# A change to a kernel

A Trainium2 kernel in raw Bass. Each change is traced through the code before it is run; then its result is given, and at the end why.

## The inputs

From the reference program:

~~~python
D_MODEL = 2048
BATCH = 1
SEQ = 256
DEPTH = 1
DEC_BATCH = 8
DEC_SEQ = 8
PAST_LEN = 256
PAGE_SIZE = 128
HEAD_DIM = 128
N_HEADS = 8
N_KV = 2
HPG = N_HEADS // N_KV
ATTN_DIM = N_HEADS * HEAD_DIM
KV_DIM = N_KV * HEAD_DIM
MIX_DIM = D_MODEL
CONV_DIM = MIX_DIM - ATTN_DIM
CONV_WIDTH = 3
CMP_BLOCK = 32
CMP_STRIDE = 16
CMP_HID = 2 * HEAD_DIM
SEL_BLOCK = 64
TOP_N = 8
WINDOW = 512
Q_BLOCK = 64
N_BUCKETS = 32
MAX_DIST = 128
N_KEYS = 128
N_EXPERTS = N_KEYS * N_KEYS
PEER_HEADS = 8
PEER_TOPK = 16
PEER_DK = 256
PEER_CHUNK = 128
PLE_DIM = 256
N_SLOTS = 4
N_BRANCH = 3
IN_COLS = ATTN_DIM + 6 * KV_DIM + N_BRANCH * N_HEADS + 3 * CONV_DIM
SPLITS = [ATTN_DIM, ATTN_DIM + 6 * KV_DIM, ATTN_DIM + 6 * KV_DIM + N_BRANCH * N_HEADS]
EPS = 1e-6
NEG = -1e30
FORCE = 1e4
kernel_name = "hybrid_nsa_shortconv_peer_step"
~~~

The reference program's inputs, by name, type and shape:

~~~text
x_prompt: float32 [1, 256, 2048]
x_sample: float32 [8, 8, 2048]
p_prompt: float32 [1, 1, 256, 256]
p_sample: float32 [1, 8, 8, 256]
cache_kv: float32 [1, 20, 128, 4, 2, 128]
state_win: float32 [1, 8, 256, 2, 2, 128]
state_conv: float32 [1, 8, 2, 1024]
page_table: int32 [8, 2]
rel_bias: float32 [32, 8]
norm1: float32 [1, 2048]
w_in: float32 [1, 2048, 5656]
qk_gain: float32 [1, 4, 128]
cmp_pe: float32 [1, 2, 32, 128]
cmp_w1: float32 [1, 2, 4096, 256]
cmp_w2: float32 [1, 2, 256, 128]
conv_w: float32 [1, 3, 1024]
conv_b: float32 [1, 1024]
out_gain: float32 [1, 2048]
w_out: float32 [1, 2048, 2048]
norm2: float32 [1, 2048]
peer_wq: float32 [1, 2048, 2048]
peer_keys: float32 [1, 2, 128, 128]
peer_u: float32 [1, 16384, 2048]
peer_v: float32 [1, 16384, 2048]
norm3: float32 [1, 2048]
ple_gate: float32 [1, 2048, 2048]
ple_proj: float32 [1, 256, 2048]
~~~

## The kernel

This version passes the check below. Parts that the changes do not touch are left out, as marked.

~~~python
import math
from contextlib import ExitStack
import numpy as np
import concourse.bass as bass
from concourse import mybir
D = 2048
KC = D // 128
NP, NB, NT = 256, 8, 8
PAST, PAGE = 256, 128
HD, NH, NG = 128, 8, 2
HPG = NH // NG
ATT = NH * HD
# ... lines 13 to 15 left out
GATES = 3 * NH
BLK, STRIDE, HID = 32, 16, 256
NWIN = PAST // STRIDE - 1
SEQS = (1 + NB) * NG
PH, PK, NKEY = 8, 16, 128
PLE = 256
EPS, NEG = 1e-6, -1e30
ROWS = (128, 128, NB * NT)
TOK = sum(ROWS)
NBUCKET, MAXDIST = 32, 128
DMAX = PAST + NT - 1
NBIAS = DMAX + 128
C_ID = 0
C_IOTA = C_ID + 128
C_PAIR = C_IOTA + PK * PK
# ... lines 31 to 33 left out
C_OH = C_VM + 1
NCST = C_OH + NBIAS
# ... lines 36 to 57 left out
def build(nc, I, O):
    fp32, i32, u32 = mybir.dt.float32, mybir.dt.int32, mybir.dt.uint32
    ALU, ACT, AX = mybir.AluOpType, mybir.ActivationFunctionType, mybir.AxisListType
    ctx = ExitStack()
    PITCH = 53200
    arena = ctx.enter_context(nc.sbuf_tensor("arena", [128, PITCH], fp32))
    bank = [ctx.enter_context(nc.psum_tensor(f"bank{i}", [128, 512], fp32)) for i in range(8)]
    bias_dram = nc.dram_tensor("bias_rows", (NH, 128, NBIAS), fp32, kind="Internal").ap()
    def sem(name):
        return ctx.enter_context(nc.semaphore(name))
    def buf(off, *dims):
        n = math.prod(dims)
        assert off + n <= PITCH
        a = arena[:, off:off + n]
        if len(dims) == 1:
            return a
        names = "abcde"[:len(dims)]
        return a.rearrange(f"p ({' '.join(names)}) -> p {' '.join(names)}",
                           **{x: d for x, d in zip(names[1:], dims[1:])})
    def rep(ap, *dims):
        return bass.AP(ap.tensor, ap.offset, [list(ap.ap[0])] + [list(d) for d in dims])
    T0 = 0
    W0 = T0 + KC * 384
    Z0 = W0 + 4 * 8 * 512
    ZC0 = Z0 + 3 * 2560
    X0 = ZC0 + 9 * 1024
    K0 = X0 + 3 * 1024
    xT = buf(T0, KC, 384)
    ring = [buf(W0 + s * 4096, 8, 512) for s in range(4)]
    z = buf(Z0, 3, 2560)
    h = buf(Z0, 3, D)
    n_tok = buf(Z0 + 3 * D, 3, D)
# ... lines 90 to 93 left out
    ident = cst[:, C_ID:C_ID + 128]
    gT = buf(K0 + NCST, 4, KC)
    qg = buf(K0 + NCST + 64, 4, HD)
    gate = buf(K0 + NCST + 576, 3, GATES)
# ... lines 98 to 102 left out
    stats = buf(S0, 256)
# ... lines 104 to 135 left out
    sv = buf(K0 + NCST + 2960 + 512, 16, PK)
    si = buf(K0 + NCST + 2960 + 768, 16, PK)
    fv = buf(K0 + NCST + 2960 + 1024, PH, PK)
    fi = buf(K0 + NCST + 2960 + 1152, PH, PK)
    fh = buf(K0 + NCST + 2960 + 1280, PH, PK)
    fl = buf(K0 + NCST + 2960 + 1408, PH, PK)
    e0 = buf(K0 + NCST + 2960 + 1536, PH, PK)
    e1 = buf(K0 + NCST + 2960 + 1664, PH, PK)
    wgt = buf(K0 + NCST + 2960 + 1792, 3, 128)
    idx = buf(K0 + NCST + 2960 + 2176, 3, 128).bitcast(i32)
    score = buf(T0, 3, D)
    cand = buf(Z0 + 6 * D, PH, PK, PK)
    scr = buf(Z0 + 7 * D, PH, PK, PK)
# ... lines 149 to 157 stand in the diff
    bias_mm, bias_sb, bias_out, bias_in = map(sem, ("bias_mm", "bias_sb", "bias_out", "bias_in"))
    w_in = [sem(f"w_in{s}") for s in range(4)]
    w_used, mm_done, mm_ev = map(sem, ("w_used", "mm_done", "mm_ev"))
    gate_ready = sem("gate_ready")
    u_ready, shift_a, shift_b, out_done = map(sem, ("u_ready", "shift_a", "shift_b", "out_done"))
    qkv_ready, vn_in = sem("qkv_ready"), sem("vn_in")
    w1_in, w2_in, pe_in_s, page_s, page_used = sem("w1_in"), sem("w2_in"), sem("pe_in"), [sem("page_in0"), sem("page_in1")], sem("page_used")
    raw_ready, cmp_mm, hid_ready, kc_mm, kc_ready, kcT_mm, cmp_done = map(sem, (
        "raw_ready", "cmp_mm", "hid_ready", "kc_mm", "kc_ready", "kcT_mm", "cmp_done"))
    s_mm, biased, exp_done, p_scaled, pt_mm, pt_ev, o_mm, o_ev = map(sem, (
        "s_mm", "biased", "exp_done", "p_scaled", "pt_mm", "pt_ev", "o_mm", "o_ev"))
    past_in, gs_mm = [sem("past_in0"), sem("past_in1")], sem("gs_mm")
    attT_mm, attT_ev = sem("attT_mm"), sem("attT_ev")
    merged, dup_in, n2_ready = sem("merged"), sem("dup_in"), sem("n2_ready")
    h_ready = sem("h_ready")
    keys_s, keys_mm, keys_ev, sc_mm, sc_ev, qT_done = map(sem, ("keys_in", "keys_mm", "keys_ev", "sc_mm", "sc_ev", "qT_done"))
    e_in, e_out, idx_ready = sem("e_in"), sem("e_out"), sem("idx_ready")
    idx_set, u_used, v_used = sem("idx_set"), sem("u_used"), sem("v_used")
    u_in = [sem(f"u_in{j}") for j in range(4)]
    v_in = [sem(f"v_in{j}") for j in range(4)]
# ... lines 178 to 187 stand in the diff
        "wq": I["peer_wq"][0].rearrange("(k p) n -> p k n", p=128),
        "gate": I["ple_gate"][0].rearrange("(k p) n -> p k n", p=128),
    }
    xp = I["x_prompt"][0].rearrange("(t p) d -> t p d", p=128)
    xs = I["x_sample"].rearrange("b t d -> (b t) d")
    cache = I["cache_kv"][0].rearrange("n p s g d -> n p (s g d)")
    swin = I["state_win"][0].rearrange("b (a p) s g d -> b p a (s g d)", p=128)
    kv_p = O[2][0].rearrange("b (t p) s g d -> (b t) p (s g d)", p=128)
    win_p = O[3][0].rearrange("b (t p) s g d -> (b t) p (s g d)", p=128)
    kv_s = O[5][0].rearrange("b t s g d -> (b t) (s g d)")
    win_s = O[6][0].rearrange("b t s g d -> b t (s g d)")
    block = ctx.enter_context(nc.Block())
    @block.sync
    def _(sp):
        def tiles_of(src_p, src_s, dst, s):
            for t in range(2):
                sp.dma_start(dst[:, t, :], src_p[t]).then_inc(s, 16)
            sp.dma_start(dst[0:64, 2, :], src_s).then_inc(s, 16)
        sp.dma_start(cst, I["cst"]).then_inc(cst_in, 16)
        tiles_of(xp, xs, h, x_in)
        for i, name in enumerate(("norm1", "norm2", "norm3", "out_gain")):
            with nc.allow_non_contiguous_dma(reason="a gain by channel"):
                sp.dma_start(gT[:, i, :], I[name][0].rearrange("(k p) -> p k", p=128)).then_inc(small_in, 16)
        sp.dma_start(tab[0:NBUCKET, :], I["rel_bias"]).then_inc(small_in, 16)
        sp.dma_start(pages[0:1, :], I["page_table"].rearrange("(o b) n -> o (b n)", o=1)).then_inc(small_in, 16)
        sp.dma_start(qg, bass.AP(I["qk_gain"].tensor, 0, [[0, 128], [HD, 4], [1, HD]])).then_inc(small_in, 16)
        sp.dma_start(cw[:, 0:3, :], bass.AP(I["conv_w"].tensor, 0, [[0, 128], [CONV, 3], [1, CONV]])).then_inc(cw_in, 16)
        sp.dma_start(cw[:, 3, :], bass.AP(I["conv_b"].tensor, 0, [[0, 128], [1, CONV]])).then_inc(cw_in, 16)
        def fill(f, src, n=512):
            sp.wait_ge(w_used, f + 1)
            sp.dma_start(ring[f % 4][:, :, 0:n], src).then_inc(w_in[f % 4], 16)
        for blk, c0 in enumerate(w_in_cols):
# ... lines 220 to 222 left out
        sp.dma_start(win_s[:, 0:PAST - NT, :], I["state_win"][0].rearrange("b t s g d -> b t (s g d)")[:, NT:, :])\
          .then_inc(out_done, 16)
        sp.wait_ge(bias_sb, 1)
        sp.dma_start(bias_dram, rep(bias_row[0:NH, :], [0, 128], [1, NBIAS])).then_inc(bias_out, 16)
        sp.wait_ge(bias_out, 16)
        bt = bias_dram.tensor
        sp.dma_start(bias_p, bass.AP(bt, DMAX - 128, [[NBIAS - 1, 128], [128 * NBIAS, NH], [1, 256]])).then_inc(bias_in, 16)
        for r in range(2 * NH):
            sp.dma_start(bias_s[NT * r:NT * r + NT, :],
                         bass.AP(bt, (r % NH) * 128 * NBIAS + DMAX - PAST, [[NBIAS - 1, NT], [1, DMAX + 1]])).then_inc(bias_in, 16)
        sp.wait_ge(u_ready, 1)
        sp.dma_start(O[4][0, 0], cu[126:128, 1, :]).then_inc(out_done, 16)
        for w in range(2):
            sp.dma_start(O[7][0][:, w, :], cu[NT - 2 + w:64:NT, 2, :]).then_inc(out_done, 16)
        for d, dst in ((1, sh1), (2, sh2)):
            for t in range(3):
                sp.dma_start(dst[d:ROWS[t], t, :], cu[0:ROWS[t] - d, t, :]).then_inc(shift_a, 16)
            sp.dma_start(dst[0:d, 1, :], cu[128 - d:128, 0, :]).then_inc(shift_a, 16)
# ... lines 241 to 246 left out
        for t in range(2):
            sp.dma_start(kv_p[t], z[:, t, 1024:2048]).then_inc(out_done, 16)
            sp.dma_start(win_p[t], z[:, t, 2048:2560]).then_inc(out_done, 16)
        sp.dma_start(kv_s, z[0:64, 2, 1024:2048]).then_inc(out_done, 16)
        for b in range(NB):
            sp.dma_start(win_s[b, PAST - NT:PAST, :], z[b * NT:b * NT + NT, 2, 2048:2560]).then_inc(out_done, 16)
            for i, c0 in enumerate((1792, 2304)):
                sp.dma_start(vn[0:NT, b, i, :], z[b * NT:b * NT + NT, 2, c0:c0 + 256]).then_inc(vn_in, 16)
# ... lines 255 to 257 left out
        for kind in range(2):
# ... lines 259 to 261 left out
            sp.dma_start(w1, I["cmp_w1"][0, kind].rearrange("(m d) h -> d m h", d=HD)).then_inc(w1_in, 16)
            sp.dma_start(w2, I["cmp_w2"][0, kind].rearrange("(a p) h -> p a h", p=128)).then_inc(w2_in, 16)
            sp.dma_start(pe_in[0:BLK, :], I["cmp_pe"][0, kind]).then_inc(pe_in_s, 16)
# ... lines 265 to 281 left out
                sp.dma_start(buf(W0 + 5120 + (((s % 2) * 2 + bb) * 2 + 1) * 1024, 2, 512), swin[b]).then_inc(past_in[s % 2], 16)
        sp.wait_ge(merged, 1)
        tiles_of(xp, xs, h, x_in)
        for blk in range(4):
            for half in range(2):
                fill(2 * (N_OUT + blk) + half, w_view["out"][:, 8 * half:8 * half + 8, 512 * blk:512 * blk + 512])
        sp.dma_start(g2, bass.AP(I["norm2"].tensor, 0, [[0, 128], [1, D]])).then_inc(dup_in, 16)
        sp.dma_start(keys_in, I["peer_keys"][0].rearrange("a n k -> n a k")).then_inc(keys_s, 16)
        sp.wait_ge(h_ready, 1)
        sp.dma_start(h[64:128, 2, :], h[0:64, 2, :]).then_inc(dup_in, 16)
# ... lines 292 to 313 stand in the diff
        def gathers(k, par):
            pool.wait_ge(idx_set, k + 1)
            for j in range(4):
                pool.wait_ge(u_used, 4 * k + j + 1)
                pool.sem_inc(slot_seen, 1)
                pool.indirect_dma_start(u_row[j], None, I["peer_u"][0],
                                        bass.IndirectOffsetOnAxis(idx4[:, par, j:j + 1], 0)).then_inc(u_in[j], 16)
            for j in range(4):
                pool.wait_ge(v_used, 4 * k + j + 1)
# ... lines 323 to 336 stand in the diff
        roots = [0]
        def root(src, dst):
            roots[0] += 1
            act.wait_ge(v_ready, roots[0])
            act.activation(dst, src, ACT.Sqrt).then_inc(root_ready, 1)
        tcount = [0]
        def odd_transposes(n, put):
            for c in range(1, n, 2):
                act.wait_ge(t_mm, tcount[0] + c + 1)
                put(act, c).then_inc(t_ev[1], 1)
            tcount[0] += n
# ... lines 348 to 350 left out
        def z_out(n, wait, dst):
# ... lines 352 to 355 left out
        for part, region in enumerate((bg, cu, sh1)):
# ... lines 357 to 374 left out
        for kind in range(2):
            if kind:
                act.wait_ge(cmp_mm, 2)
            act.activation(raw[:, 0:NG, :], qkT[:, 8 + 2 * kind:10 + 2 * kind, 0:256], ACT.Copy).then_inc(raw_ready, 1)
            def raw_out(e, c):
                dst = raw[:, 2 + 2 * c:4 + 2 * c, :].rearrange("p g (a x) -> p a g x", a=2)
# ... lines 381 to 383 left out
            for hb in range(2):
                act.wait_ge(cmp_mm, 2 * kind + hb + 1)
                act.activation(pecol[:, hb:hb + 1], bank[hb][:, SEQS * NWIN:SEQS * NWIN + 1], ACT.Copy).then_inc(e_out, 1)
                act.wait_ge(e_out, 2 * kind + hb + 1)
# ... lines 388 to 396 left out
        def prompt_pt(u):
# ... lines 398 to 405 left out
            act.activation(pT[0:nc_, u % 2, 512:640], bank[2 + u % 2][0:nc_, 128:256], ACT.Copy).then_inc(pt_ev, 1)
        def prompt_o(u):
            t, hh = u // NH, u % NH
            act.wait_ge(o_mm, u + 1)
            act.activation(att[:, t, hh * HD:hh * HD + HD], bank[6 + u % 2][:, 0:HD], ACT.Copy).then_inc(o_ev, 1)
# ... lines 411 to 422 left out
        for s in range(4):
# ... lines 424 to 430 left out
            act.activation(pT[0:NWIN, 0, 768:896], bank[5][0:NWIN, 256:384], ACT.Copy).then_inc(pt_ev, 1)
# ... lines 432 to 436 left out
        for i in range(2):
            act.wait_ge(attT_mm, i + 1)
            act.activation(att[0:64, 2, 512 * i:512 * i + 512], bank[i][0:64, :], ACT.Copy).then_inc(attT_ev, 1)
        root(stats[:, 120:126], stats[:, 126:132])
        odd_transposes(KC, lambda e, c: e.activation(xT[:, c, 0:TOK], bank[7][:, 0:TOK], ACT.Copy, scale=gT[:, 3, c:c + 1]))
        root(stats[:, 136:139], stats[:, 139:142])
        odd_transposes(KC, lambda e, c: e.activation(xT[:, c, :], bank[7][:, 0:384], ACT.Copy))
        for blk in range(4):
            act.wait_ge(mm_done, N_WQ + blk + 1)
            for sub in range(4):
                ins = act.activation(qT[:, 4 * blk + sub, :], bank[4 * (blk % 2) + sub][:, 0:384], ACT.Copy)
            ins.then_inc(qT_done, 1)
        act.wait_ge(keys_mm, 1)
        act.activation(keysT, bank[0][:, 0:256].rearrange("p (a b) -> p a b", a=2), ACT.Copy).then_inc(keys_ev, 1)
        for t in range(3):
# ... lines 452 to 480 stand in the diff
        def step(ins):
            steps[0] += 1
            ins.then_inc(dve_step, 1)
            dve.wait_ge(dve_step, steps[0])
        roots = [0]
        def inv_rms(ss, v, y, t, width):
            step(dve.tensor_scalar(v, ss, 1.0 / width, EPS, ALU.mult, ALU.add))
            dve.sem_inc(v_ready, 1)
            roots[0] += 1
            dve.wait_ge(root_ready, roots[0])
            step(dve.reciprocal(y, y))
            step(dve.tensor_tensor(t, y, y, ALU.mult))
            step(dve.tensor_tensor(t, t, v, ALU.mult))
            step(dve.tensor_scalar(t, t, -0.5, 1.5, ALU.mult, ALU.add))
            step(dve.tensor_tensor(y, y, t, ALU.mult))
        tcount = [0]
        def even_transposes(n, put):
            for c in range(0, n, 2):
                dve.wait_ge(t_mm, tcount[0] + c + 1)
                put(dve, c).then_inc(t_ev[0], 1)
            tcount[0] += n
        def squares(src, junk, acc):
            return dve.tensor_tensor_reduce(out=junk, in0=src, in1=src, scale=1.0, scalar=0.0,
                                            op0=ALU.mult, op1=ALU.add, accum_out=acc)
# ... lines 505 to 513 left out
        ins.then_inc(hn_ready, 1)
# ... lines 515 to 525 left out
        dve.sem_inc(u_ready, 1)
# ... lines 527 to 563 left out
        dve.sem_inc(qkv_ready, 1)
# ... lines 565 to 571 left out
        for kind in range(2):
# ... lines 573 to 581 left out
            dve.sem_inc(raw_ready, 1)
# ... lines 583 to 607 left out
        dve.sem_inc(cmp_done, 1)
        step(dve.tensor_reduce(gs, g24, AX.X, ALU.add))
        def bias_max(u, par, parts):
# ... lines 611 to 616 left out
            dve.sem_inc(biased, 1)
        def weigh(u, par, parts, gates_, mask):
# ... lines 619 to 626 left out
            dve.sem_inc(p_scaled, 1)
        def prompt_parts(u):
# ... lines 629 to 632 left out
            c0 = BLK - 1 if t else BLK - 1 + 128
# ... lines 634 to 668 left out
        ins.then_inc(hn_ready, 1)
        even_transposes(KC, lambda e, c: e.tensor_scalar(xT[:, c, 0:TOK], bank[6][:, 0:TOK], gT[:, 3, c:c + 1], None, ALU.mult))
        dve.wait_ge(x_in, 96)
        for blk in range(4):
# ... lines 673 to 677 left out
        step(dve.memset(stats[:, 136:139], 0.0))
        dve.wait_ge(mm_ev, 2 + 16)
        dve.sem_inc(h_ready, 1)
        dve.wait_ge(dup_in, 32)
        for t in range(3):
            ins = squares(h[:, t, :], n_tok[:, t, :], stats[:, 136 + t:137 + t])
        step(ins)
        inv_rms(stats[:, 136:139], stats[:, 136:139], stats[:, 139:142], stats[:, 160:163], D)
        for t in range(3):
            ins = dve.scalar_tensor_tensor(out=n_tok[:, t, :], in0=h[:, t, :], scalar=stats[:, 139 + t:140 + t],
                                           in1=g2, op0=ALU.mult, op1=ALU.mult)
# ... lines 689 to 749 stand in the diff
                ins = dve.tensor_tensor_reduce(out=u_row[j], in0=u_row[j], in1=n_tok[:, t, :], scale=1.0, scalar=0.0,
                                               op0=ALU.mult, op1=ALU.add, accum_out=a4[:, par, j:j + 1])
# ... lines 752 to 757 stand in the diff
            for j in range(4):
                src = ident if t < 2 else cst[:, C_PAIR:C_PAIR + 64]
                ins = dve.tensor_scalar(diag[:, par, j, 0:(128 if t < 2 else 64)], src, w4[:, par, j:j + 1], None, ALU.mult)
            ins.then_inc(diag_ready, 1)
        def add_peer(t):
            dve.wait_ge(peer_mm, t + 1)
# ... lines 764 to 808 stand in the diff
        pe.sem_inc(w_used, 4)
        runs = [0]
        evs = [0, 0]
        def transposes(n, src_of):
            for c in range(n):
                par = c % 2
                if evs[par] >= 1:
                    pe.wait_ge(t_ev[par], evs[par])
                for dst, src, rows in src_of(c):
                    ins = pe.transpose(bank[6 + par][0:src.shape[1], dst:dst + rows], src, ident[0:rows, 0:rows])
                ins.then_inc(t_mm, 1)
                evs[par] += 1
        def tok_tiles(src, rows=ROWS):
            return lambda c: [(128 * t, src(t, c)[0:rows[t], :], rows[t]) for t in range(3)]
# ... lines 823 to 827 left out
        pe.wait_ge(hn_ready, 1)
# ... lines 829 to 832 left out
        def product(n, done, f, par, width=512):
            pe.wait_ge(mm_ev, done)
            for half in range(2):
                slot = (2 * par + half) % 4
                pe.wait_ge(w_in[slot], f)
# ... lines 838 to 842 left out
        def blocks(first, count):
            with pe.Fori(0, count // 2) as i:
                for par in range(2):
                    product(None, i * 2 + (first + par + 1), i * 16 + (8 * first + 16), par)
                    pe.wait_ge(w_used, i * 4 + (4 + 2 * (first + par + 1)))
                    pe.sem_inc(mm_done, 1)
        blocks(0, 6)
        blocks(6, 4)
        for n in (10, 11):
            product(None, n + 1, 16 * (n // 2) + 16, n % 2, 512 if n == 10 else GATES)
            pe.wait_ge(w_used, 4 + 2 * (n + 1))
            pe.sem_inc(mm_done, 1)
# ... lines 855 to 858 left out
        for kind in range(2):
            def page_blocks(b):
                return [(128 * (2 * a + g), page_in[:, b % 2, a, g * HD:g * HD + HD], 128) for a in range(2) for g in range(2)]
            for b in range(NB):
# ... lines 863 to 869 left out
                pe.wait_ge(t_mm, sum(evs))
                pe.sem_inc(page_used, 1)
# ... lines 872 to 922 left out
        def values(u):
# ... lines 924 to 933 left out
            pe.transpose(bank[2 + par][0:ncmp, 128:256], pb[:, par, 512:512 + ncmp], ident).then_inc(pt_mm, 1)
# ... lines 935 to 951 left out
        for s in range(4):
# ... lines 953 to 980 left out
            pe.transpose(bank[5][0:NWIN, 256:384], pb[:, 0, 528:528 + NWIN], ident).then_inc(pt_mm, 1)
# ... lines 982 to 1004 left out
        pe.wait_ge(hn_ready, 2)
        pe.sem_inc(merged, 1)
# ... lines 1007 to 1010 left out
        pe.wait_ge(hn_ready, 3)
# ... lines 1012 to 1014 left out
        for blk in range(4):
# ... lines 1016 to 1018 left out
            for half in range(2):
                slot = (2 * blk + half) % 4
                pe.wait_ge(w_in[slot], 16 * (n // 2) + 16)
# ... lines 1022 to 1027 left out
            pe.sem_inc(mm_done, 1)
        pe.wait_ge(qT_done, 4)
        pe.wait_ge(keys_s, 16)
        for a in range(2):
            ins = pe.transpose(bank[0][:, 128 * a:128 * a + 128], keys_in[:, a, :], ident)
        ins.then_inc(keys_mm, 1)
        pe.wait_ge(keys_ev, 1)
        for t in range(3):
            for q in range(4):
                if t == 2:
                    pe.wait_ge(sc_ev, q + 1)
                for j in range(4):
                    c = 4 * q + j
                    ins = pe.matmul(bank[4 * (t % 2) + q][:, 128 * j:128 * j + 128], qT[:, c, 128 * t:128 * t + 128],
# ... lines 1042 to 1047 stand in the diff
            for j in range(4):
                pe.wait_ge(v_in[j], (k + 1) * 16)
                for q in range(4):
# ... lines 1051 to 1092 stand in the diff
    ctx.close()
_INS = ["x_prompt", "x_sample", "p_prompt", "p_sample", "cache_kv", "state_win", "state_conv", "page_table", "rel_bias",
        "norm1", "w_in", "qk_gain", "cmp_pe", "cmp_w1", "cmp_w2", "conv_w", "conv_b", "out_gain", "w_out", "norm2",
        "peer_wq", "peer_keys", "peer_u", "peer_v", "norm3", "ple_gate", "ple_proj"]
_OUTS = [(1, NP, D), (NB, NT, D), (1, 1, NP, 4, NG, HD), (1, 1, NP, 2, NG, HD), (1, 1, 2, CONV),
         (1, NB, NT, 4, NG, HD), (1, NB, PAST, 2, NG, HD), (1, NB, 2, CONV)]
def kernel(**inputs):
    import concourse.bacc as bacc
    from concourse.bass_utils import run_bass_kernel_spmd
    nc = bacc.Bacc("TRN2", target_bir_lowering=False, num_devices=1)
    arrays, ins = {}, {}
# ... lines 1104 to 1106 left out
        ins[name] = nc.dram_tensor(f"in_{name}", a.shape, mybir.dt.from_np(a.dtype), kind="ExternalInput").ap()
    arrays["in_cst"] = shape_constants()
    ins["cst"] = nc.dram_tensor("in_cst", (128, NCST), mybir.dt.float32, kind="ExternalInput").ap()
# ... lines 1110 to 1113 left out
~~~

## The check

Each version is built for the chip and then run in the instruction-level simulator with its race detector on. The run must end, and the outputs must be finite and agree with the reference within bounds. A version can fail by a data race, a semaphore race, a deadlock, NaN or inf, wrong values, a read of memory that it has not written, or a refusal by the build. The simulator fills memory that was never written with NaN and refuses most reads of bytes that still belong to an earlier tile.

## Change 1, to the kernel above

~~~diff
--- before.py
+++ after.py
@@ -149,9 +149,13 @@
     u_row = [buf(W0 + j * D, D) for j in range(4)]
     v_row = [buf(W0 + (4 + j) * D, D) for j in range(4)]
     ple_w = buf(Z0 + 6 * D, 2, D)
-    p_in = buf(K0 + NCST + 3984, 3, PLE)
-    pleT = buf(K0 + NCST + 3984 + 768, 2, TOK)
-    sig = buf(K0 + NCST + 912, 2, 3, 512)
+    p_in = buf(K0 + NCST + 5520, 3, PLE)
+    pleT = buf(K0 + NCST + 6288, 2, TOK)
+    sig = buf(K0 + NCST + 912, 2, 512)
+    hT = buf(T0, KC, 256)
+    hT_s = buf(T0, KC, 64)
+    gate_w = [n_tok[:, 0, :], n_tok[:, 1, :], buf(T0 + KC * 256, D)]
+    gate_w = [g.rearrange("p (k n) -> p k n", k=4) for g in gate_w]
     x_in, cst_in, small_in, cw_in, dve_step, hn_ready = map(sem, ("x_in", "cst_in", "small_in", "cw_in", "dve_step", "hn_ready"))
     v_ready, root_ready = sem("v_ready"), sem("root_ready")
     t_mm, t_ev = sem("t_mm"), [sem("t_ev_dve"), sem("t_ev_act")]
@@ -178,10 +182,20 @@
     dots, gelu_done, diag_ready, peer_mm = map(sem, ("dots", "gelu_done", "diag_ready", "peer_mm"))
     ple_in, pleT_mm, pleT_ev, ple_mm, sig_ready, y_ready = map(sem, ("ple_in", "pleT_mm", "pleT_ev", "ple_mm", "sig_ready", "y_ready"))
     loop_step, slot_seen = sem("loop_step"), sem("slot_seen")
+    h_seen = sem("h_seen")
+    gw_in = [sem(f"gate_w_in{j}") for j in range(3)]
+    gw_used, p_in_s, hT_mm, hT_ev, gate_mm = map(sem, ("gate_w_used", "p_in", "hT_mm", "hT_ev", "gate_mm"))
     N_Z, N_OUT, N_WQ, N_GATE = 0, 12, 16, 20
     w_in_cols = [QKV + GATES + 512 * i for i in range(6)] + [512 * i for i in range(5)] + [QKV]
     TBLOCKS = [HD * i for i in range(NH)] + [1024, 1152, 1280, 1408, 1536, 1664, 2048, 2176]
     GROUPS = (PH * PK // 4, PH * PK // 4, PH * PK // 8)
+    LAST = GROUPS[0] + GROUPS[1]
+    PICKING = 16
+    def gate_quarters(i):
+        if i < 4:
+            return []
+        b, j = divmod(i - 4, 3)
+        return [4 * b + q for q in ((0,), (1,), (2, 3))[j]]
     w_view = {
         "in": I["w_in"][0].rearrange("(k p) n -> p k n", p=128),
         "out": I["w_out"][0].rearrange("(k p) n -> p k n", p=128),
@@ -292,22 +306,36 @@
         for blk in range(4):
             for half in range(2):
                 fill(2 * (N_WQ + blk) + half, w_view["wq"][:, 8 * half:8 * half + 8, 512 * blk:512 * blk + 512])
+        tiles_of(I["p_prompt"][0, 0].rearrange("(t p) d -> t p d", p=128),
+                 I["p_sample"][0].rearrange("b t d -> (b t) d"), p_in, p_in_s)
         sp.wait_ge(idx_ready, 3)
         sp.dma_start(ple_w, I["ple_proj"][0].rearrange("(k p) n -> p k n", p=128)).then_inc(ple_in, 16)
-        sp.wait_ge(h_ready, 2)
-        tiles_of(I["p_prompt"][0, 0].rearrange("(t p) d -> t p d", p=128),
-                 I["p_sample"][0].rearrange("b t d -> (b t) d"), p_in, ple_in)
+        sp.wait_ge(u_used, 4 + 4 * LAST)
+        yp = O[0][0].rearrange("(t p) d -> t p d", p=128)
+        ys = O[1].rearrange("b t d -> (b t) d")
+        def y_out(b):
+            sp.wait_ge(y_ready, b + 1)
+            cols = slice(512 * b, 512 * b + 512)
+            for t in range(2):
+                sp.dma_start(yp[t][:, cols], h[:, t, cols]).then_inc(out_done, 16)
+        for q in range(16):
+            if q >= 3:
+                sp.wait_ge(gw_used, q - 2)
+            sp.dma_start(gate_w[q % 3], w_view["gate"][:, 4 * (q % 4):4 * (q % 4) + 4, 512 * (q // 4):512 * (q // 4) + 512])\
+              .then_inc(gw_in[q % 3], 16)
+            if q >= 8 and q % 4 == 0:
+                y_out(q // 4 - 2)
+        y_out(2)
+        sp.wait_ge(u_used, 4 + 4 * (LAST + GROUPS[2]))
+        sp.wait_ge(v_used, 4 + 4 * (LAST + GROUPS[2]))
         for blk in range(4):
             for half in range(2):
                 fill(2 * (N_GATE + blk) + half, w_view["gate"][:, 8 * half:8 * half + 8, 512 * blk:512 * blk + 512])
-        yp = O[0][0].rearrange("(t p) d -> t p d", p=128)
-        ys = O[1].rearrange("b t d -> (b t) d")
+        y_out(3)
         for blk in range(4):
-            sp.wait_ge(y_ready, blk + 1)
+            sp.wait_ge(y_ready, 4 + blk + 1)
             cols = slice(512 * blk, 512 * blk + 512)
-            for t in range(3):
-                dst = yp[t][:, cols] if t < 2 else ys[:, cols]
-                sp.dma_start(dst, h[0:ROWS[t], t, cols]).then_inc(out_done, 16)
+            sp.dma_start(ys[:, cols], h[0:64, 2, cols]).then_inc(out_done, 16)
         sp.wait_ge(out_done, 16 * (1 + 3 + 5 + NB + 12))
     @block.gpsimd
     def _(pool):
@@ -323,14 +351,9 @@
                 pool.sem_inc(slot_seen, 1)
                 pool.indirect_dma_start(v_row[j], None, I["peer_v"][0],
                                         bass.IndirectOffsetOnAxis(idx4[:, par, j:j + 1], 0)).then_inc(v_in[j], 16)
-        base = 0
-        for t in range(3):
-            gathers(base, 0)
-            with pool.Fori(0, (GROUPS[t] - 2) // 2) as i:
-                for jj in range(2):
-                    gathers(i * 2 + (base + 1 + jj), (1 + jj) % 2)
-            gathers(base + GROUPS[t] - 1, 1)
-            base += GROUPS[t]
+        with pool.Fori(0, sum(GROUPS) // 2) as i:
+            for par in range(2):
+                gathers(i * 2 + par, par)
     @block.scalar
     def _(act):
         act.sem_inc(mm_ev, 2)
@@ -452,29 +475,58 @@
             for q in range(4):
                 act.wait_ge(sc_mm, 4 * t + q + 1)
                 act.activation(score[:, t, 512 * q:512 * q + 512], bank[4 * (t % 2) + q][:, :], ACT.Copy).then_inc(sc_ev, 1)
-        for t in range(3):
+        act.wait_ge(pleT_mm, 1)
+        for c in range(2):
+            ins = act.activation(pleT[:, c, :], bank[c][:, 0:TOK], ACT.Copy)
+        ins.then_inc(pleT_ev, 1)
+        def pick_exp(t):
             act.wait_ge(e_in, t + 1)
             act.activation(fv, fv, ACT.Exp).then_inc(e_out, 1)
+        def gate_sigmoid(b):
+            act.wait_ge(gate_mm, b + 1)
+            if b:
+                act.wait_ge(y_ready, b)
+            for t in range(2):
+                ins = act.activation(sig[:, t, :], bank[4 + t][:, :], ACT.Sigmoid, scale=stats[:, 147 + t:148 + t])
+            ins.then_inc(sig_ready, 1)
         def gelu(k, par):
             act.wait_ge(dots, k + 1)
             act.activation(w4[:, par, :], a4[:, par, :], ACT.Gelu_apprx_tanh).then_inc(gelu_done, 1)
-        base = 0
-        for t in range(3):
-            gelu(base, 0)
-            with act.Fori(0, (GROUPS[t] - 2) // 2) as i:
-                for jj in range(2):
-                    gelu(i * 2 + (base + 1 + jj), (1 + jj) % 2)
-            gelu(base + GROUPS[t] - 1, 1)
-            base += GROUPS[t]
-        root(stats[:, 144:147], stats[:, 147:150])
-        odd_transposes(KC, lambda e, c: e.activation(xT[:, c, 0:TOK], bank[7][:, 0:TOK], ACT.Copy, scale=gT[:, 2, c:c + 1]))
+        pick_exp(0)
+        for i in range(PICKING):
+            if i == 7:
+                pick_exp(1)
+            if i == 14:
+                pick_exp(2)
+            gelu(i, i % 2)
+        with act.Fori(0, (GROUPS[0] - PICKING) // 2) as i:
+            for jj in range(2):
+                gelu(i * 2 + (PICKING + jj), jj)
+        with act.Fori(0, GROUPS[1] // 2) as i:
+            for jj in range(2):
+                gelu(i * 2 + (GROUPS[0] + jj), jj)
+        for i in range(GROUPS[2]):
+            if i == 2:
+                root(stats[:, 144:146], stats[:, 147:149])
+            if i in (3, 4):
+                act.wait_ge(hT_mm, i - 2)
+                for j in range(4):
+                    c = 8 * (i - 3) + 4 + j
+                    ins = act.activation(hT[:, c, :], bank[6 + j // 2][:, 256 * (j % 2):256 * (j % 2) + 256], ACT.Copy,
+                                         scale=gT[:, 2, c:c + 1])
+                ins.then_inc(hT_ev, 1)
+            if i in (7, 10, 13):
+                gate_sigmoid((i - 7) // 3)
+            gelu(LAST + i, i % 2)
+        gate_sigmoid(3)
+        root(stats[:, 146:147], stats[:, 149:150])
+        odd_transposes(KC, lambda e, c: e.activation(hT_s[:, c, :], bank[7][:, 0:64], ACT.Copy, scale=gT[:, 2, c:c + 1]))
         for blk in range(4):
             act.wait_ge(mm_done, N_GATE + blk + 1)
             if blk >= 2:
-                act.wait_ge(y_ready, blk - 1)
-            for t in range(3):
-                ins = act.activation(sig[0:ROWS[t], blk % 2, t, :], bank[t][0:ROWS[t], :], ACT.Sigmoid)
-            ins.then_inc(sig_ready, 1)
+                act.wait_ge(y_ready, 4 + blk - 1)
+            act.activation(sig[0:64, blk % 2, :], bank[blk % 2][0:64, :], ACT.Sigmoid, scale=stats[0:64, 149:150])\
+               .then_inc(sig_ready, 1)
     @block.vector
     def _(dve):
         steps = [0]
@@ -689,61 +741,69 @@
         ins.then_inc(hn_ready, 1)
         even_transposes(KC, lambda e, c: e.tensor_copy(xT[:, c, :], bank[6][:, 0:384]))
         iota = cst[:, C_IOTA:C_IOTA + PK * PK]
-        for t in range(3):
-            dve.wait_ge(sc_ev, 4 * t + 4)
-            if t == 0:
-                dve.wait_ge(sc_ev, 12)
-            cut = scr.rearrange("p a b c -> p (a b c)")
-            def top16(n, width, src, val, ix):
-                for half in range(2):
-                    o = slice(8 * half, 8 * half + 8)
-                    for r in range(n):
-                        ins = dve.max(val[:, r, o], (cut if half else src)[:, r * width:r * width + width])
-                    step(ins)
-                    for r in range(n):
-                        ins = dve.max_index(ix[:, r, o].bitcast(u32), val[:, r, o],
-                                            (cut if half else src)[:, r * width:r * width + width])
-                    step(ins)
-                    if half == 0:
-                        for r in range(n):
-                            ins = dve.match_replace(cut[:, r * width:r * width + width], val[:, r, o],
-                                                    src[:, r * width:r * width + width], -3.0e38)
-                        step(ins)
-            top16(16, NKEY, score[:, t, :], sv, si)
-            step(dve.tensor_copy(si, si.bitcast(u32)))
-            for r in range(PH):
-                ins = dve.tensor_tensor(cand[:, r], rep(sv[:, 2 * r, :], [1, PK], [0, PK]),
-                                        rep(sv[:, 2 * r + 1, :], [0, PK], [1, PK]), ALU.add)
+        cut = scr.rearrange("p a b c -> p (a b c)")
+        def best8(half, n, width, src, val, ix):
+            o = slice(8 * half, 8 * half + 8)
+            src_ = cut if half else src
+            for r in range(n):
+                ins = dve.max(val[:, r, o], src_[:, r * width:r * width + width])
             step(ins)
-            top16(PH, PK * PK, cand.rearrange("p a b c -> p (a b c)"), fv, fi)
+            for r in range(n):
+                ins = dve.max_index(ix[:, r, o].bitcast(u32), val[:, r, o], src_[:, r * width:r * width + width])
+            step(ins)
+            if half == 0:
+                for r in range(n):
+                    ins = dve.match_replace(cut[:, r * width:r * width + width], val[:, r, o],
+                                            src[:, r * width:r * width + width], -3.0e38)
+                step(ins)
+        def pick(t, part):
+            flat = cand.rearrange("p a b c -> p (a b c)")
             fiu = fi.bitcast(u32)
-            dve.tensor_scalar(fh.bitcast(u32), fiu, 4, None, ALU.logical_shift_right)
-            step(dve.tensor_scalar(fl.bitcast(u32), fiu, PK - 1, None, ALU.bitwise_and))
-            dve.tensor_copy(fh, fh.bitcast(u32))
-            step(dve.tensor_copy(fl, fl.bitcast(u32)))
-            for side, (pos, e) in enumerate(((fh, e0), (fl, e1))):
+            if part == 0:
+                best8(0, 16, NKEY, score[:, t, :], sv, si)
+            elif part == 1:
+                best8(1, 16, NKEY, score[:, t, :], sv, si)
+                step(dve.tensor_copy(si, si.bitcast(u32)))
+                for r in range(PH):
+                    ins = dve.tensor_tensor(cand[:, r], rep(sv[:, 2 * r, :], [1, PK], [0, PK]),
+                                            rep(sv[:, 2 * r + 1, :], [0, PK], [1, PK]), ALU.add)
+                step(ins)
+            elif part == 2:
+                best8(0, PH, PK * PK, flat, fv, fi)
+            elif part == 3:
+                best8(1, PH, PK * PK, flat, fv, fi)
+                dve.tensor_scalar(fh.bitcast(u32), fiu, 4, None, ALU.logical_shift_right)
+                step(dve.tensor_scalar(fl.bitcast(u32), fiu, PK - 1, None, ALU.bitwise_and))
+                dve.tensor_copy(fh, fh.bitcast(u32))
+                step(dve.tensor_copy(fl, fl.bitcast(u32)))
+            elif part < 6:
+                side = part - 4
+                pos, e = ((fh, e0), (fl, e1))[side]
                 step(dve.tensor_tensor(cand, rep(pos, [PK, PH], [1, PK], [0, PK]),
                                        rep(iota, [0, PH], [PK, PK], [1, PK]), ALU.is_equal))
                 step(dve.tensor_tensor(cand, cand, rep(si[:, side, :], [2 * PK, PH], [0, PK], [1, PK]), ALU.mult))
                 step(dve.tensor_reduce(e, cand, AX.X, ALU.add))
-            step(dve.scalar_tensor_tensor(out=e0, in0=e0, scalar=float(NKEY), in1=e1, op0=ALU.mult, op1=ALU.add))
-            step(dve.tensor_copy(idx[:, t, :], e0.rearrange("p a b -> p (a b)")))
-            step(dve.tensor_copy(e1[:, :, 0], fv[:, :, 0]))
-            step(dve.tensor_tensor(fv, fv, rep(e1, [PK, PH], [0, PK]), ALU.subtract))
-            dve.sem_inc(e_in, 1)
-            dve.wait_ge(e_out, 4 + t + 1)
-            step(dve.tensor_reduce(e1[:, :, 0], fv, AX.X, ALU.add))
-            step(dve.reciprocal(e1[:, :, 1], e1[:, :, 0]))
-            step(dve.tensor_tensor(wgt[:, t, :].rearrange("p (a b) -> p a b", a=PH), fv,
-                                   rep(e1[:, :, 1], [PK, PH], [0, PK]), ALU.mult))
-            if t == 2:
-                step(dve.tensor_copy(wgt[64:128, 2, 0:64], wgt[64:128, 2, 64:128]))
-                step(dve.tensor_copy(idx[64:128, 2, 0:64], idx[64:128, 2, 64:128]))
-            dve.sem_inc(idx_ready, 1)
+            else:
+                step(dve.scalar_tensor_tensor(out=e0, in0=e0, scalar=float(NKEY), in1=e1, op0=ALU.mult, op1=ALU.add))
+                step(dve.tensor_copy(idx[:, t, :], e0.rearrange("p a b -> p (a b)")))
+                step(dve.tensor_copy(e1[:, :, 0], fv[:, :, 0]))
+                step(dve.tensor_tensor(fv, fv, rep(e1, [PK, PH], [0, PK]), ALU.subtract))
+                dve.sem_inc(e_in, 1)
+                dve.wait_ge(e_out, 4 + t + 1)
+                step(dve.tensor_reduce(e1[:, :, 0], fv, AX.X, ALU.add))
+                step(dve.reciprocal(e1[:, :, 1], e1[:, :, 0]))
+                step(dve.tensor_tensor(wgt[:, t, :].rearrange("p (a b) -> p a b", a=PH), fv,
+                                       rep(e1[:, :, 1], [PK, PH], [0, PK]), ALU.mult))
+                if t == 2:
+                    step(dve.tensor_copy(wgt[64:128, 2, 0:64], wgt[64:128, 2, 64:128]))
+                    step(dve.tensor_copy(idx[64:128, 2, 0:64], idx[64:128, 2, 64:128]))
+                dve.sem_inc(idx_ready, 1)
+        dve.wait_ge(sc_ev, 12)
+        for part in range(7):
+            pick(0, part)
         dve.sem_inc(u_used, 4)
         dve.sem_inc(v_used, 4)
-        loop_steps = [0]
-        def group(k, par, t, c0):
+        def group(k, par, t, c0, between=None):
             dve.tensor_copy(idx4[:, par, :], idx[:, t, c0]).then_inc(idx_set, 1)
             for j in range(4):
                 dve.wait_ge(u_in[j], (k + 1) * 16)
@@ -752,6 +812,8 @@
                 ins.then_inc(u_used, 1)
             dve.wait_ge(u_used, k * 4 + 8)
             dve.sem_inc(dots, 1)
+            if between:
+                between()
             dve.wait_ge(gelu_done, k + 1)
             dve.tensor_tensor(w4[:, par, :], w4[:, par, :], wgt[:, t, c0], ALU.mult).then_inc(loop_step, 1)
             dve.wait_ge(loop_step, k + 1)
@@ -764,45 +826,63 @@
             for q in range(4):
                 v = h[0:ROWS[t], t, 512 * q:512 * q + 512]
                 ins = dve.tensor_tensor(v, bank[4 * (t % 2) + q][0:ROWS[t], :], v, ALU.add)
-            return ins
-        base = 0
-        for t in range(3):
-            group(base, 0, t, slice(0, 4))
-            if t:
-                step(add_peer(t - 1))
-            with dve.Fori(0, (GROUPS[t] - 2) // 2) as i:
-                for jj in range(2):
-                    k = i * 2 + (base + 1 + jj)
-                    dve.wait_ge(v_used, k * 4 - 0)
-                    group(k, (1 + jj) % 2, t, bass.ds(i * 8 + 4 * (1 + jj), 4))
-            group(base + GROUPS[t] - 1, 1, t, slice(4 * GROUPS[t] - 4, 4 * GROUPS[t]))
-            base += GROUPS[t]
-        step(add_peer(2))
-        dve.sem_inc(h_ready, 1)
-        for t in range(3):
-            ins = squares(h[0:ROWS[t], t, :], n_tok[0:ROWS[t], t, :], stats[0:ROWS[t], 144 + t:145 + t])
-        step(ins)
-        inv_rms(stats[:, 144:147], stats[:, 144:147], stats[:, 147:150], stats[:, 160:163], D)
-        for t in range(3):
-            ins = dve.tensor_scalar(n_tok[0:ROWS[t], t, :], h[0:ROWS[t], t, :], stats[0:ROWS[t], 147 + t:148 + t], None, ALU.mult)
-        ins.then_inc(hn_ready, 1)
-        even_transposes(KC, lambda e, c: e.tensor_scalar(xT[:, c, 0:TOK], bank[6][:, 0:TOK], gT[:, 2, c:c + 1], None, ALU.mult))
-        for c in range(2):
-            dve.wait_ge(pleT_mm, c + 1)
-            dve.tensor_copy(pleT[:, c, :], bank[c][:, 0:TOK]).then_inc(pleT_ev, 1)
+            step(ins)
+            dve.sem_inc(h_seen, 1)
+        def gate_rms():
+            for t in range(2):
+                step(squares(h[:, t, :], buf(Z0 + 8 * D, D), stats[:, 144 + t:145 + t]))
+            inv_rms(stats[:, 144:146], stats[:, 144:146], stats[:, 147:149], stats[:, 160:162], D)
+        def prompt_y(b):
+            dve.wait_ge(sig_ready, b + 1)
+            for t in range(2):
+                ins = dve.tensor_tensor(sig[:, t, :], sig[:, t, :], bank[6 + t][:, :], ALU.mult)
+            step(ins)
+            for t in range(2):
+                v = h[:, t, 512 * b:512 * b + 512]
+                ins = dve.tensor_tensor(v, v, sig[:, t, :], ALU.add)
+            step(ins)
+            dve.sem_inc(y_ready, 1)
+        def hT_out(rnd):
+            dve.wait_ge(hT_mm, rnd + 1)
+            for j in range(4):
+                c = 8 * rnd + j
+                ins = dve.tensor_scalar(hT[:, c, :], bank[4 + j // 2][:, 256 * (j % 2):256 * (j % 2) + 256],
+                                        gT[:, 2, c:c + 1], None, ALU.mult)
+            ins.then_inc(hT_ev, 1)
+        def diag_free(k):
+            dve.wait_ge(v_used, k * 4 - 4 + 4)
+        for i in range(PICKING):
+            if i >= 2:
+                diag_free(i)
+            group(i, i % 2, 0, slice(4 * i, 4 * i + 4),
+                  (lambda: pick(1 + (i - 1) // 7, (i - 1) % 7)) if 1 <= i <= 14 else None)
+        with dve.Fori(0, (GROUPS[0] - PICKING) // 2) as i:
+            for jj in range(2):
+                diag_free(i * 2 + (PICKING + jj))
+                group(i * 2 + (PICKING + jj), jj, 0, bass.ds(i * 8 + 4 * (PICKING + jj), 4))
+        with dve.Fori(0, GROUPS[1] // 2) as i:
+            for jj in range(2):
+                diag_free(i * 2 + (GROUPS[0] + jj))
+                group(i * 2 + (GROUPS[0] + jj), jj, 1, bass.ds(i * 8 + 4 * jj, 4))
+        extra = {0: lambda: add_peer(0), 1: lambda: add_peer(1), 2: gate_rms, 3: lambda: hT_out(0), 4: lambda: hT_out(1),
+                 7: lambda: prompt_y(0), 10: lambda: prompt_y(1), 13: lambda: prompt_y(2)}
+        for i in range(GROUPS[2]):
+            diag_free(LAST + i)
+            group(LAST + i, i % 2, 2, slice(4 * i, 4 * i + 4), extra.get(i))
+        add_peer(2)
+        ins = squares(h[0:64, 2, :], n_tok[0:64, 2, :], stats[0:64, 146:147])
+        ins.then_inc(h_ready, 1)
+        dve.wait_ge(h_ready, 2)
+        inv_rms(stats[:, 146:147], stats[:, 146:147], stats[:, 149:150], stats[:, 160:161], D)
+        prompt_y(3)
+        even_transposes(KC, lambda e, c: e.tensor_scalar(hT_s[:, c, :], bank[6][:, 0:64], gT[:, 2, c:c + 1], None, ALU.mult))
         for blk in range(4):
-            dve.wait_ge(sig_ready, blk + 1)
-            for t in range(3):
-                r = ROWS[t]
-                s = sig[0:r, blk % 2, t, :]
-                ins = dve.tensor_tensor(s, s, bank[3 + t][0:r, :], ALU.mult)
-            step(ins)
+            dve.wait_ge(sig_ready, 4 + blk + 1)
+            s = sig[0:64, blk % 2, :]
+            step(dve.tensor_tensor(s, s, bank[2 + blk % 2][0:64, :], ALU.mult))
             dve.sem_inc(ple_mm, 1)
-            for t in range(3):
-                r = ROWS[t]
-                v = h[0:r, t, 512 * blk:512 * blk + 512]
-                ins = dve.tensor_tensor(v, v, sig[0:r, blk % 2, t, :], ALU.add)
-            step(ins)
+            v = h[0:64, 2, 512 * blk:512 * blk + 512]
+            step(dve.tensor_tensor(v, v, s, ALU.add))
             dve.sem_inc(y_ready, 1)
     @block.tensor
     def _(pe):
@@ -1042,6 +1122,13 @@
                                     keysT[:, c % 2, :], start=True, stop=True)
                 ins.then_inc(sc_mm, 1)
         pe.wait_ge(sc_ev, 12)
+        pe.wait_ge(p_in_s, 48)
+        for c in range(2):
+            for t in range(3):
+                ins = pe.transpose(bank[c][:, 128 * t:128 * t + ROWS[t]], p_in[0:ROWS[t], t, 128 * c:128 * c + 128],
+                                   ident[0:ROWS[t], 0:ROWS[t]])
+        ins.then_inc(pleT_mm, 1)
+        pe.wait_ge(pleT_ev, 1)
         def weighted_rows(k, par, t, first, last):
             m = 128 if t < 2 else 64
             pe.wait_ge(diag_ready, k + 1)
@@ -1051,42 +1138,77 @@
                     ins = pe.matmul(bank[4 * (t % 2) + q][0:m, :], diag[:, par, j, 0:m], v_row[j][:, 512 * q:512 * q + 512],
                                     start=(first and j == 0), stop=(last and j == 3))
                 ins.then_inc(v_used, 1)
-        base = 0
-        for t in range(3):
-            weighted_rows(base, 0, t, True, False)
-            with pe.Fori(0, (GROUPS[t] - 2) // 2) as i:
-                for jj in range(2):
-                    weighted_rows(i * 2 + (base + 1 + jj), (1 + jj) % 2, t, False, False)
-            weighted_rows(base + GROUPS[t] - 1, 1, t, False, True)
-            base += GROUPS[t]
-            pe.wait_ge(v_used, 4 * base + 4)
+        def tile_done(n):
+            pe.wait_ge(v_used, 4 * n + 4)
             pe.sem_inc(peer_mm, 1)
-        pe.wait_ge(hn_ready, 4)
-        transposes(KC, tok_tiles(lambda t, c: n_tok[:, t, 128 * c:128 * c + 128]))
-        pe.wait_ge(ple_in, 64)
-        for c in range(2):
-            for t in range(3):
-                ins = pe.transpose(bank[c][:, 128 * t:128 * t + ROWS[t]], p_in[0:ROWS[t], t, 128 * c:128 * c + 128],
-                                   ident[0:ROWS[t], 0:ROWS[t]])
-            ins.then_inc(pleT_mm, 1)
-        pe.wait_ge(pleT_ev, 2)
+        end0, end1 = GROUPS[0], LAST
+        weighted_rows(0, 0, 0, True, False)
+        with pe.Fori(0, (GROUPS[0] - 2) // 2) as i:
+            for jj in range(2):
+                weighted_rows(i * 2 + (1 + jj), (1 + jj) % 2, 0, False, False)
+        weighted_rows(end0 - 1, 1, 0, False, True)
+        tile_done(end0)
+        weighted_rows(end0, 0, 1, True, False)
+        with pe.Fori(0, (GROUPS[1] - 2) // 2) as i:
+            for jj in range(2):
+                weighted_rows(i * 2 + (end0 + 1 + jj), (1 + jj) % 2, 1, False, False)
+        weighted_rows(end1 - 1, 1, 1, False, True)
+        tile_done(end1)
+        for i in range(GROUPS[2]):
+            if i == 0:
+                pe.wait_ge(h_seen, 1)
+            weighted_rows(end1 + i, i % 2, 2, i == 0, i == GROUPS[2] - 1)
+            if i in (2, 3):
+                pe.wait_ge(h_seen, 2)
+                if i == 3:
+                    pe.wait_ge(hT_ev, 2)
+                for j in range(8):
+                    c = 8 * (i - 2) + j
+                    for t in range(2):
+                        ins = pe.transpose(bank[4 + j // 2][:, 256 * (j % 2) + 128 * t:256 * (j % 2) + 128 * t + 128],
+                                           h[:, t, 128 * c:128 * c + 128], ident)
+                ins.then_inc(hT_mm, 1)
+            for q in gate_quarters(i):
+                blk, part = divmod(q, 4)
+                if part == 0:
+                    if blk == 0:
+                        pe.wait_ge(hT_ev, 4)
+                        pe.wait_ge(ple_in, 16)
+                    else:
+                        pe.wait_ge(y_ready, blk)
+                    for t in range(2):
+                        for c in range(2):
+                            pe.matmul(bank[6 + t][:, :], pleT[:, c, 128 * t:128 * t + 128], ple_w[:, c, 512 * blk:512 * blk + 512],
+                                      start=(c == 0), stop=(c == 1))
+                pe.wait_ge(gw_in[q % 3], 16 * (q // 3 + 1))
+                for t in range(2):
+                    for k in range(4):
+                        ins = pe.matmul(bank[4 + t][:, :], hT[:, 4 * part + k, 128 * t:128 * t + 128], gate_w[q % 3][:, k, :],
+                                        start=(part == 0 and k == 0), stop=(part == 3 and k == 3))
+                ins.then_inc(gw_used, 1)
+                if part == 3:
+                    pe.wait_ge(gw_used, q + 1)
+                    pe.sem_inc(gate_mm, 1)
+        tile_done(end1 + GROUPS[2])
+        pe.wait_ge(h_ready, 2)
+        pe.wait_ge(y_ready, 4)
+        transposes(KC, lambda c: [(0, h[0:64, 2, 128 * c:128 * c + 128], 64)])
         pe.wait_ge(t_ev[0], evs[0])
         pe.wait_ge(t_ev[1], evs[1])
         for blk in range(4):
             n = N_GATE + blk
-            if blk:
-                pe.wait_ge(ple_mm, blk)
-            for t in range(3):
-                for c in range(2):
-                    pe.matmul(bank[3 + t][0:ROWS[t], :], pleT[:, c, 128 * t:128 * t + ROWS[t]],
-                              ple_w[:, c, 512 * blk:512 * blk + 512], start=(c == 0), stop=(c == 1))
+            if blk >= 2:
+                pe.wait_ge(ple_mm, blk - 1)
+                pe.wait_ge(sig_ready, 4 + blk - 1)
+            for c in range(2):
+                pe.matmul(bank[2 + blk % 2][0:64, :], pleT[:, c, 256:TOK], ple_w[:, c, 512 * blk:512 * blk + 512],
+                          start=(c == 0), stop=(c == 1))
             for half in range(2):
                 slot = (2 * blk + half) % 4
                 pe.wait_ge(w_in[slot], 16 * (n // 2) + 16)
-                for t in range(3):
-                    for k in range(8):
-                        ins = pe.matmul(bank[t][0:ROWS[t], :], xT[:, 8 * half + k, 128 * t:128 * t + ROWS[t]],
-                                        ring[slot][:, k, :], start=(half == 0 and k == 0), stop=(half == 1 and k == 7))
+                for k in range(8):
+                    ins = pe.matmul(bank[blk % 2][0:64, :], hT_s[:, 8 * half + k, :], ring[slot][:, k, :],
+                                    start=(half == 0 and k == 0), stop=(half == 1 and k == 7))
                 ins.then_inc(w_used, 1)
             pe.wait_ge(w_used, 4 + 2 * (n + 1))
             pe.sem_inc(mm_done, 1)
~~~

### Trace

1. Hunks in order.
 - Buffers: `p_in` and `pleT` move to K0+NCST+5520 and +6288; `sig` shrinks to (2,512); `hT`, `hT_s` and three `gate_w` slots are new, over T0 and `n_tok`.
 - Semaphores: `h_seen`, `gw_in[3]`, `gw_used`, `p_in_s`, `hT_mm`, `hT_ev`, `gate_mm`. Constants: LAST=64, PICKING=16, `gate_quarters`.
 - sync: early `p_in` load, 16 gate quarters, `y_out`, late ring fills for the sample.
 - gpsimd: one loop over 80 groups.
 - scalar: `pleT` copies, `pick_exp`, interleaved sigmoids and `hT` copies.
 - vector: picks for tiles 1 and 2 become parts run inside groups; `gate_rms`, `hT_out`, `prompt_y`.
 - tensor: early `pleT` transposes, `hT` transposes and gate matmuls inside tile 2, sample tail.

2. Group counts. PH*PK=128, so GROUPS=(32,32,16), LAST=64, total 80. `pool.Fori(0, 40)` covers k=0..79, par=k%2. Vector: 16 unrolled, then 8 trips of 2 (16..31), 16 trips (32..63), 16 unrolled (64..79). Scalar has the same split. PE: 0, then 15 trips of 2 (1..30), 31; 32, 33..62, 63; 64..79. All agree. Column slices: `bass.ds(i*8 + 4*(16+jj), 4)` gives 64 at i=0 and 124 at i=7, jj=1. Correct.

3. `diag` and `w4` reuse. `diag_free(k)` waits v_used >= 4k. Initially v_used=4, and each group adds 4 from PE, so 4k means groups 0..k-2 are complete, which is the last reader of this parity. Groups 0 and 1 have no earlier reader. The first-group wait in the old code was similarly placed.

4. `idx4` reuse: group k writes idx4[par] while gathers k-2 may still use it. Group k-1 of vector waited u_in for k-1, and v gathers of k-2 are complete because PE consumed them (v_used >= 4k). The vector's wait at `diag_free(k)` precedes the copy. Ordered.

5. Pick parts between groups. Group i in 1..14 runs `pick(1+(i-1)//7, (i-1)%7)`. i=7 is pick(1,6), which raises e_in to 2; scalar runs `pick_exp(1)` at i==7 before `gelu(7)`. `dots` 8 was already raised before `between`, so scalar meets e_in first and then gelu. At i=14, pick(2,6) meets `pick_exp(2)`. The e_out wait is 4+t+1. No cycle.
 Do the pick buffers collide with gather rows? `score` is T0..T0+6144, equal to KC*384=6144, so W0=T0+6144. `u_row`/`v_row` fill W0..W0+16384, exactly up to Z0. Score is intact. `cand` is Z0+6D and `scr` Z0+7D; n_tok is Z0+3D..6D. `cand` is 8*16*16=2048=D. Disjoint.

6. `ple_w` is buf(Z0+6D, 2, D), covering Z0+6D..8D, over `cand` and `scr`. Sync waits idx_ready 3 before loading. idx_ready 3 is raised at the end of pick(2,6), after each step on those bytes. `gate_rms` junk sits at Z0+8D..9D. Z0 to X0 is 7680+9216=16896 and X0 to K0 another 3072, so Z0+9D=18432 lies in the X region, before K0 (Z0+19968). What X0 holds this late is in left-out lines (g2 or gains possibly). g2 was read before the picks; `gT` and `cst` live in K0. h is Z0..Z0+3D. The printed readers after this point need none of it unless diag or a4 sits there, which is in lines 149 onward or 104–135, partly left out.

7. `p_in` at K0+NCST+5520, 768 long, to 6288; `pleT` 2*320=640, to 6928. Total: T0 6144, W0 end 22528, X0 = 22528+7680+9216=39424, K0=42496. NCST: C_IOTA=128, C_PAIR=384, then unknown to C_OH, plus NBIAS = 263+128=391. With C_PAIR about 64 and a few columns more, NCST is near 845, so the end is near 42496+845+6928=50269, under 53200. The `assert off + n <= PITCH` holds for both. `p_in` is now loaded while wq runs, so what it overlies is the question: `wgt` ends at 2960+2176=5136 and `idx` at 5136+384=5520. It starts exactly after `idx`. Buffers above are in left-out lines; the load follows the `fill` of wq, after h_ready 1, so attention buffers are dead by then. `keysT`, `keys_in`, `qT`, `g2` are in left-out lines.

8. `sig` at +912, 2*512=1024, to 1936. Old extent was 3072, to 3984, and that covered sv and si at 3472..; the smaller one avoids 2960+512. Sigmoid for the sample uses `sig[0:64, blk%2, :]`. The first sample write, blk 0, follows `gate_sigmoid(3)` whose reader is `prompt_y(3)`. Scalar waits mm_done N_GATE+1, and PE waits y_ready 4 before the tail. `prompt_y(3)` raised that. Ordered.

9. `hT` is T0..T0+4096, `gate_w[2]` at T0+4096..6144: both over `score`, read last in pick(2,0), i=8. `gate_w[0]`,`[1]` are n_tok tiles 0 and 1. Sync waits u_used >= 4+4*64=260: every dot of group 63 done, so the n_tok tiles 0 and 1 are free, and score dead. Later dots use n_tok[:,2] only. u_used is bumped per j on vector completion. Good.
 `hT_s` KC*64=1024 words over `hT`: written after PE's `transposes`, which follows y_ready 4 and all gate matmuls (gate_mm 4). Good.

10. PSUM banks. t=2 accumulates in banks 0..3, tile 1 in 4..7. PE group 64 writes banks 0..3 after h_seen 1; h_seen is raised by `add_peer(0)`, run in group 64's `between`. Could this deadlock? add_peer waits peer_mm 1, raised after group 31. Vector needs diag_free(64) = v_used 256, groups up to 62. Fine. Then group 65's diag_free wants v_used >= 260, i.e. group 63. Group 66 wants 264, group 64. Fine.
 Tile 1 begins at k=32 with banks 4..7, whose last reader is sc_ev, waited. Tile 0 in banks 0..3 follows pleT_ev 1, after scalar's copies of bank 0 and 1. Both pleT copies: only the last carries the increment, and the ScalarE queue is strict FIFO per the Trainium skill's PSUM page.

11. hT rounds. PE at i=2: h_seen 2 (add_peer(1) in group 65), 16 transposes over banks 4..7 (256 columns each half-bank), hT_mm 1. Vector takes banks 4,5 in group 67's `between`, scalar banks 6,7 at i=3. Each bumps hT_ev. PE at i=3 waits hT_ev 2. hT_mm 2 is read at i=4. Vector at i=3 waits hT_mm 1, raised after PE's group 66, whose diag is already given. At i=4, hT_mm 2 follows PE's group 67, whose diag was written after gelu 67. No cycle. Scalar at i=3 waits hT_mm 1 before gelu(67): also reachable. Channels: vector c=8r..8r+3, banks 4,5; scalar 8r+4..+7, banks 6,7; matches `4 + j//2`.
 Can hT_ev 2 be met by anything but round 0? Each engine's second increment needs hT_mm 2, raised later. Exact.

12. Scale of the transposed h: `hT` holds h·gain unnormalised, and the sigmoid scales by stats[147+t], token on the partition. Right. `gate_rms` runs at group 66, raising v_ready; scalar `root` at i==2 before gelu(66). dots 67 was raised first. Roots count: the printed order is 144:146 then 146:147, the same in both engines.

13. Gate quarters: i=4→q0, 5→q1, 6→q2,3; 7→q4; 8→5; 9→6,7; 10→8; 13→12; 15→14,15. 16 in all. At i=4 blk 0 waits hT_ev 4, given by vector group 68 and scalar i=4. PE's group 68 diag needs gelu 68, after those. Fine. At i=7, q=4 waits y_ready 1, raised in `prompt_y(0)` in group 71's `between`; that waits sig_ready 1, scalar i==7 `gate_sigmoid(0)`, waiting gate_mm 1, raised after PE i=6. PE i=6 needs diag 70, done. Good. Scalar at b=1 waits y_ready 1: fine. Matmul of blk 1 writes banks 4,5 after y_ready 1, so sigmoid reads are over.

14. Sync order against quarters. q=3 waits gw_used 1. `y_out(0)` at q=8 waits y_ready 1, needing quarters 0..3 only. At q=12 `y_out(1)` needs quarters 4..7. After q=15, `y_out(2)` needs 8..11. No cycle. gw_in[q%3] at 16*(q//3+1): slot reuse happens only after gw_used, so one DMA in flight per semaphore.

15. Does gate slot q%3=0 wait properly? q=3 waits gw_used >= 1, q0 complete. gw_used is bumped on the last matmul; PE completes in order. Good.

16. Sample tail. fill f=40.. waits w_used f+1; initial 4 plus 2*20=44 by wq's end, so f=40 wants 41, met, and f=44 wants 45. Ring overlies u_row/v_row (8*D=16384): guarded by u_used and v_used >= 4+320=324. v_used total 4+320: met only at the end. fill n values: N_GATE=20, w_in threshold 16*(20//2)+16=176: slot 0's fills f=0,4,…,40 are 11, 176. Right.
 h_ready: the earlier sem_inc makes 1, squares makes 2. `add_peer(2)` with step, then squares writes n_tok[:,2], whose last reader is the dot on the same queue, waited through u_used. n_tok tile 2 is not gate_w. stats 146:147 rows 64..127: memset covers only 136:139 in printed lines; `inv_rms(stats[:,146:147])` reads 128 rows while squares wrote `stats[0:64,146:147]`. Is 144:147 written elsewhere? The old version did the same for t=2 with rows 0:64 and read `stats[:,144:147]`, and passes, so some unprinted line initialises that column. Only rows 0:64 are used.

17. `inv_rms` scratch in `gate_rms` 160:162, later 160:161; stepped. `squares` at `h_ready` uses the increment and a wait 2. `step(squares)` fine. In `prompt_y(3)`, bank 6,7 read, then PE `transposes` writes bank 6,7 after y_ready 4. evs waits: t_ev counts continue; unaffected. tcount on both engines adds KC. Good.

18. Tail PSUM: banks 2,3 ple, 0,1 gate. `tile_done` then h_ready 2 follows add_peer(2), which read banks 0..3. blk 2 waits ple_mm 1 (bank 2 read) and sig_ready 5 (bank 0 read). sig_ready after 4 prompts plus blk-1: blk 2→5, blk 3→6. Right. Scalar at blk 2 waits y_ready 5. Right.

19. out_done total: 2 per block over 4 blocks plus 4 is 12, unchanged from 3*4. `y_out(3)` placed after the fills: fill f=44 needs w_used 45 from the PE tail, which needs y_ready 4, not y_out. Fine. y_out reads h tiles 0,1, written no more; PE h transposes are reads.

20. Early `p_in` on sync: the p_in_s wait 48 counts three loads, all required. p_in tile 2 loads 64 rows and PE reads 64. `pleT` is fully written at 320 columns. `mm_ev`, `keysT` reads precede.
 Semaphore totals: the added ten (h_seen, three gw_in, six others counted with p_in_s) join roughly 110, well below the 256 the Trainium skill's overview gives.

21. Forecast. Every handshake in the printed lines closes. The riskiest new access is the gate-quarter load over n_tok tiles 0,1 and score, closed by `sp.wait_ge(u_used, 4 + 4 * LAST)`. The residual risk is unseen occupants at K0+NCST+5520 and Z0+8D, where lines are left out. The version is expected to pass.

Verdict before the run: it passes the check (chance of passing: 70 in 100).

### Result

The version passed the check.

## Why change 1 passed

A near version failed with a data race:

~~~text
RaceCondition: Single-core race (core 0)
WRITE(arena) without proper synchronization with prior op WRITE(arena) which is DVE instruction #1868, but this WRITE is only synchronized with DVE instructions through #1867.
Prior Instruction I-3699 : DVE TENSOR_TENSOR_REDUCE out=[dt.float32@arena_set+38912:[[53200, 128], [1, 2048]], dt.float32@arena_set+51072:[[53200, 128], [1, 1]]] in=[dt.float32@arena_set+22528:[[53200, 128], [1, 2048]], dt.float32@arena_set+22528:[[53200, 128], [1, 2048]], 0, 1] isa_opcode=174 verify=True op_name=TENSOR_TENSOR_REDUCE rd1_en=True subdim=0 shape=CustomDveShape.TTSS imm2=0.0 row=1 perf_max=0 stateful=False 
[cut]
~~~

From that version to this one:

~~~diff
--- before.py
+++ after.py
@@ -831,6 +831,5 @@
         def gate_rms():
             for t in range(2):
-                ins = squares(h[:, t, :], buf(Z0 + 8 * D, D), stats[:, 144 + t:145 + t])
-            step(ins)
+                step(squares(h[:, t, :], buf(Z0 + 8 * D, D), stats[:, 144 + t:145 + t]))
             inv_rms(stats[:, 144:146], stats[:, 144:146], stats[:, 147:149], stats[:, 160:162], D)
         def prompt_y(b):
~~~

`gate_rms` is the fragile spot. It squares prompt tiles 0 and 1 for their sums, and both calls pass the same scratch output, `buf(Z0 + 8 * D, D)`; only the input tile and accumulator column change with `t`. The line that keeps it right is `step(squares(h[:, t, :], buf(Z0 + 8 * D, D), stats[:, 144 + t:145 + t]))`: `step` increments `dve_step` on the instruction and makes the vector queue wait for that value before the second square is issued.

The near version called `step(ins)` once after the loop, so nothing waited between the two writes. Its message fits: Z0 is 6144 + 16384 = 22528, and Z0 + 8·2048 = 38912, the output offset printed for DVE #1868, whose input at 22528 is `h` tile 0. The later WRITE, synchronized only through #1867, is likely the tile 1 square; its text is cut.

The deciding rule, that the vector engine's overlapping writes need synchronization between them, comes from the message. The Trainium skill's VectorE page measures only stale same-engine read-after-write, not write-after-write; the pair on a chip is not run.

The two older square loops that are printed also stepped once, but wrote a separate `n_tok[:, t, :]` for each tile, so no output was shared.

The trace in hindsight. The forecast was right. No single step decided it: the handshake traces in steps 10 to 19 held on recount, but the line that mattered got only "`step(squares)` fine" in step 17, and step 6 looked at what the junk bytes overlay, not at the two squares sharing them. Step 20 is false in "the added ten (h_seen, three gw_in, six others": one, three and five (`gw_used`, `p_in_s`, `hT_mm`, `hT_ev`, `gate_mm`) make nine. Its "roughly 110" is a miscount too: the printed `sem` calls make 91 before the change and 100 after. Step 3's last sentence is false: in the old code `dve.wait_ge(v_used, k * 4 - 0)` stood only inside the loop, and the first group of a tile had no such wait. Step 19's "written no more" holds only for the columns that each `y_out(b)` sends, since `prompt_y` still writes later columns of tiles 0 and 1. Step 7's NCST "near 845" and step 16's unprinted initialiser were guesses or rested on left-out lines, as did the occupants doubted in steps 6 and 7. The pass settles for the checker that these places raise no fault; it does not identify the occupants.

To carry over. When a loop of vector instructions is given one shared scratch output instead of one per tile, check that a wait or an explicit drain stands between successive writes, even if the scratch is never read.
